# A change to a kernel

A Trainium2 kernel in Tile for eight cores. Each change is traced through the code before it is run; then its result is given, and at the end why.

## The inputs

From the reference program:

~~~python
D_MODEL = 1024
BATCH = 1
SEQ = 1024
DEPTH = 1
D_MIX = D_MODEL
POOL_WINDOWS = (2, 4, 8, 16)
POOL_GROUPS = len(POOL_WINDOWS)
POOL_CH = 64
POOL_WIDTH = POOL_GROUPS * POOL_CH
MAX_WIN = max(POOL_WINDOWS)
HGRN_WIDTH = D_MIX - POOL_WIDTH
HGRN_HEAD_DIM = 128
HGRN_HEADS = HGRN_WIDTH // HGRN_HEAD_DIM
CHUNK = 64
D_FF = 4 * D_MODEL
RMS_EPS = 1e-5
IN_WIDTH = POOL_WIDTH + 4 * HGRN_WIDTH
GRID_W = 64
NA_HEADS = 8
NA_HEAD_DIM = 64
D_ATTN = NA_HEADS * NA_HEAD_DIM
NA_KH = 8
NA_KW = 16
Q_BLOCK_W = 16
K_BLOCK_W = 2 * NA_KW
N_COL_BLOCKS = GRID_W // Q_BLOCK_W
CONV_CH = 512
CONV_K = 31
D_FF_2 = 2816
FFN_CONV_K = 3
D_IN = 3 * D_ATTN + 2 * CONV_CH + 2 * D_MODEL
EPS = 1e-6
NEG = -1e30
_drawn_inputs = setup_float32
def setup_float32(seed=0):
    out = dict(first_inputs(seed))
    for name, value in second_inputs(seed + 1).items():
        if name != "x":
            out[name + "_2"] = value
    return out
def setup_float32(seed=0):
    import zlib
    import numpy as np
    out = dict(_drawn_inputs(seed))
    spreads = {}
    factors = {'b_in_2': 7.935,
     'rpb_2': 7.892,
     'conv_dw_b_2': 8.0,
     'conv_ln_b_2': 21.567,
     'ffn_dw_b_2': 7.827,
     'conv_ln_g_2': 2.672}
    for name, (base, spread) in spreads.items():
        noise = np.random.default_rng([zlib.crc32(name.encode()), seed]).standard_normal(out[name].shape)
        drawn = base * np.exp(spread * noise) if base else spread * noise
        out[name] = __import__('jax').numpy.asarray(drawn.astype(out[name].dtype))
    for name, factor in factors.items():
        out[name] = (out[name] * factor).astype(out[name].dtype)
    return out
def setup_inputs():
    return {k: jnp.asarray(v).astype(jnp.bfloat16) for k, v in setup_float32(0).items()}
~~~

## The kernel

This version passes the check below. Parts that the changes do not touch are left out, as marked.

~~~python
import numpy as np
import concourse.bass as bass
from concourse import mybir
from concourse.libnrt import (
    TRN2_NUM_CORES_PER_NODE,
    PhysicalAddress,
    get_dma_mask_from_physical,
    logical_to_physical_core_id,
)
from concourse.kernels.custom_comms.operand import DstId, remote_transfer
BF = mybir.dt.bfloat16
F32 = mybir.dt.float32
U8 = mybir.dt.uint8
AF = mybir.ActivationFunctionType
OP = mybir.AluOpType
AX = mybir.AxisListType
DBG = None
NSEM = 18
NEG = -1e30
WSTART = [min(max(c - 2, 0), 3) for c in range(8)]
def input_shard_spec():
    a = ("core_a", "core_b", "hbm")
    return {
        "w_up": (None, None, a),
        "w_down": (None, a, None),
        "w_down_2": (None, a, None),
    }
def _p2p(tc, cc, parts, dsts_of, per):
    node = TRN2_NUM_CORES_PER_NODE
    def phys(lg, nid):
        return logical_to_physical_core_id(lg, nid, trn_type="TRN2")
    same = all(phys(l, 0) == phys(l, 1) for l in range(node))
    for arm in tc.SwitchCoreId([mybir.EngineType.Pool], n=node if same else 4 * node):
# ... lines 34 to 41 left out
        for sem, ap_fn in parts:
# ... lines 43 to 62 left out
            if trs:
                cc.remote_dma_fused(trs)
def _wait_rank0(tc, cc, sem, n, acquire):
    for arm in tc.SwitchCoreId([mybir.EngineType.Pool], n=TRN2_NUM_CORES_PER_NODE):
        if arm.logical % 8 == 0:
            cc.wait_inc(sem, n, acquire=acquire)
def _tables():
    import ml_dtypes
# ... lines 71 to 115 left out
def kernel(tc, ins, outs):
    nc = tc.nc
    out = outs[0]
    T = _tables()
    I = {k: v[0] if len(v.shape) > 1 else v for k, v in ins.items()}
    pid = nc.sync.partition_id()
    v_pid = nc.vector.partition_id()
    G = [list(range(8))]
    PE, V, S, P, SY = nc.tensor, nc.vector, nc.scalar, nc.gpsimd, nc.sync
    def const(name):
        a = T[name]
        return nc.inline_tensor(a, name="ct_" + name)
    from contextlib import ExitStack
    es = ExitStack()
    with es:
        wp = es.enter_context(tc.sbuf_pool(name="wp", bufs=1))
        cp = es.enter_context(tc.sbuf_pool(name="cp", bufs=1))
        pb = es.enter_context(tc.psum_pool(name="pb", bufs=3))
        dp = es.enter_context(tc.tile_pool(name="dp", bufs=1, space=bass.MemoryType.DRAM))
        def big(dtype=F32):
            return pb.tile([128, 1024 if dtype == F32 else 2048], dtype, name="big", tag="big", bufs=3)
        turn = [0]
        def small(dtype=F32, slot=None):
            if slot is None:
                slot = turn[0]
                turn[0] ^= 1
            return pb.tile([128, 512 if dtype == F32 else 1024], dtype, name="sm", tag="sm%d" % slot, bufs=1)
        def gate(ap, src):
            P.tensor_copy(ap, src)
        ag = cp.tile([128, 2, 8, 512], BF, name="ag")
        rs = cp.tile([128, 2, 8, 512], BF, name="rs")
        stf = cp.tile([128, 8192], BF, name="stf")
        st = stf[:, 0:6400].rearrange("p (r f) -> p r f", r=8)
        kall = stf[:, 0:4096].rearrange("p (r f) -> p r f", r=8)
        vall = stf[:, 4096:8192].rearrange("p (r f) -> p r f", r=8)
        hal = cp.tile([128, 4, 4, 16], BF, name="hal")
        P.memset(hal[:], 0.0)
        ones = cp.tile([128, 512], BF, name="ones")
        P.memset(ones[:], 1.0)
        es_mix = ExitStack()
        mp = es_mix.enter_context(tc.sbuf_pool(name="mp", bufs=1))
        xs = mp.tile([128, 1024], BF, name="xs")
        SY.dma_start(out=xs[:], in_=I["x"][bass.ds(pid * 128, 128), :])
        rows = cp.tile([84, 128], BF, name="rows")
        S.dma_start(out=rows[0:8, :], in_=I["norm_mix_g"].rearrange("(a b) -> a b", b=128))
        w1 = wp.tile([128, 8, 3584], BF, name="w1", tag="w1")
        w1src = I["w_in"].rearrange("(k p) f -> p k f", p=128)
        def lw1(lo, hi, k0=0, k1=8):
            SY.dma_start(out=w1[:, k0:k1, lo:hi], in_=w1src[:, k0:k1, lo:hi])
        ident = cp.tile([128, 128], BF, name="ident")
        S.dma_start(out=ident[:], in_=const("ident")[:, :])
        lw1(1024, 1408)
        xh = mp.tile([16, 1024], BF, name="xh")
        SY.dma_start(out=xh[:], in_=I["x"][bass.ds((pid * 128 + 1008) % 1024, 16), :])
        lw1(1408, 1792)
        seg = mp.tile([128, 768], BF, name="seg")
        S.dma_start(out=seg[:], in_=const("seg")[:, :])
        lw1(1792, 2560, 0, 4)
        lw1(1792, 2560, 4, 8)
        lm = mp.tile([128, 2, 4, 128], U8, name="lm")
        lw1(256, 640)
        lw1(640, 1024)
        vr = cp.tile([128, 1024], BF, name="vr")
        vrow = {}
        bo = mp.tile([128, 4, 128], BF, name="bo")
        bh = mp.tile([16, 4, 128], BF, name="bh")
        pw = mp.tile([128, 2, 64], BF, name="pw")
        pm = mp.tile([128, 8], F32, name="pm")
        wo = wp.tile([128, 8, 1024], BF, name="wo", tag="wo")
        wu = wp.tile([128, 8, 512], BF, name="wu", tag="mA")
        wd = wp.tile([128, 4, 1024], BF, name="wd", tag="mB")
        rows2 = cp.tile([124, 128], BF, name="rows2")
        rows3 = cp.tile([24, 128], BF, name="rows3")
        seg8 = mp.tile([128, 48], F32, name="seg8")
        V.memset(seg8[:], 1.0)
        V.memset(seg8[:].rearrange("p (h r) -> p h r", r=8)[:, :, 0:1], 0.0)
        mhalf = cp.tile([128, 8], F32, name="mhalf")
# ... lines 193 to 221 left out
        def rstd_of(dst, ss, n, scale, eps, pool):
            t = pool.tile([128, n], F32, name="rst_t", tag="rst_t%d" % n, bufs=2)
            V.tensor_scalar(out=t[:], in0=ss, scalar1=scale, scalar2=eps, op0=OP.mult, op1=OP.add)
            P.tensor_tensor(out=dst, in0=t[:], in1=mhalf[:, 0:n], op=OP.pow)
        def warm(n, ap=None):
            ps = small()
            ap = ones[:] if ap is None else ap
            for _ in range(n):
                PE.matmul(ps[:], ap[:, 0:128], ap, start=True, stop=True)
        vec = cp.tile([128, 84], F32, name="vec")
        cc = es.enter_context(
            tc.collective(replica_groups=G, shared_outs=[ag[:], rs[:], stf[:], hal[:]], sems=NSEM)
        )
        sem = cc.sems
        x1 = cp.tile([128, 1024], F32, name="x1")
        hs = cp.tile([128, 1024], BF, name="hs")
        ss6 = cp.tile([128, 16], F32, name="ss6")
        def send_ag(c, s0):
            cc.remote_dma_broadcast_einops(ag[:, c], hs[:, c * 512 : (c + 1) * 512], remote_sem=sem[s0 + c], repeat="R p f -> S p R f")
        ET = mybir.EngineType
        es_pe = ExitStack()
        es_pe.enter_context(tc.manual_schedule(engines={ET.PE, ET.Activation, ET.DVE, ET.Pool}))
        with es_mix:
            warm(12)
            ss = mp.tile([128, 2], F32, name="ss")
            sq = mp.tile([128, 1024], BF, name="sq", tag="zc")
            S.activation(sq[:], xs[:], AF.Square, accum_out=ss[:, 0:1])
            gp = small(BF)
            PE.transpose(gp[:, 0:8], rows[0:8, :], ident[0:8, 0:8])
            rx = mp.tile([128, 1], F32, name="rx")
            rstd_of(rx[:], ss[:, 0:1], 1, 1.0 / 1024, 1e-5, mp)
            V.tensor_copy(vec[:, 0:8], gp[:, 0:8])
            rxh = mp.tile([16, 1], F32, name="rxh")
            th = mp.tile([16, 1], F32, name="th")
            sqh = mp.tile([16, 1024], BF, name="sqh", tag="sp")
            xn = mp.tile([128, 1024], BF, name="xn", tag="dk", bufs=3)
            hT = mp.tile([128, 8, 128], BF, name="hT")
            for c in range(2):
                V.tensor_scalar(out=xn[:, c * 512 : (c + 1) * 512], in0=xs[:, c * 512 : (c + 1) * 512], scalar1=rx[:], scalar2=None, op0=OP.mult)
            for c in range(2):
                ps = small(BF)
                for k in range(4):
                    kk = c * 4 + k
                    PE.transpose(ps[:, k * 128 : k * 128 + 128], xn[:, kk * 128 : (kk + 1) * 128], ident[:])
                p3 = ps[:, 0:512].rearrange("p (k t) -> p k t", k=4)
                if c == 0:
                    V.tensor_tensor(out=hT[:, 0:4, :], in0=p3, in1=vec[:, 0:4].unsqueeze(2).to_broadcast([128, 4, 128]), op=OP.mult)
                else:
                    for k in range(2):
                        S.activation(hT[:, 4 + k, :], ps[:, k * 128 : (k + 1) * 128], AF.Copy, scale=vec[:, 4 + k : 5 + k])
                    V.tensor_tensor(out=hT[:, 6:8, :], in0=p3[:, 2:4], in1=vec[:, 6:8].unsqueeze(2).to_broadcast([128, 2, 128]), op=OP.mult)
            def proj_T(ps, lo, nb):
                for j in range(nb):
                    for k in range(8):
                        PE.matmul(ps[:, j * 128 : (j + 1) * 128], w1[:, k, lo + j * 128 : lo + (j + 1) * 128], hT[:, k, :], start=(k == 0), stop=(k == 7))
                return ps
            def proj(ps, lo, n, lhs=None, m=128, ks=range(8)):
                lhs = hT if lhs is None else lhs
                for c0 in range(0, n, 512):
                    c1 = min(n, c0 + 512)
                    for k in ks:
                        PE.matmul(ps[0:m, c0:c1], lhs[:, k, 0:m], w1[:, k, lo + c0 : lo + c1], start=(k == 0), stop=(k == 7))
                return ps
# ... lines 285 to 289 left out
            zc = mp.tile([128, 768], F32, name="zc", tag="zc")
            ez = mp.tile([128, 768], F32, name="ez", tag="ez")
            sp = mp.tile([128, 768], F32, name="sp", tag="sp")
            kT = mp.tile([128, 768], BF, name="kT")
            nb = mp.tile([128, 768], F32, name="nb")
            dk = mp.tile([128, 768], F32, name="dk", tag="dk", bufs=3)
            ek = mp.tile([128, 768], BF, name="ek", tag="ek", bufs=3)
            kd = mp.tile([128, 768], BF, name="kd", tag="qk", bufs=3)
            kdt = mp.tile([128, 768], BF, name="kdt")
            vt = mp.tile([128, 768], BF, name="vt")
            sts = mp.tile([128, 800], BF, name="sts")
            rem = mp.tile([128, 6], F32, name="rem")
            sc = mp.tile([128, 6, 128], BF, name="sc")
            tq = mp.tile([128, 768], F32, name="tq", tag="sp")
            qT = mp.tile([128, 768], BF, name="qT")
            qi = mp.tile([128, 768], BF, name="qi")
            eb = mp.tile([128, 768], BF, name="eb")
# ... lines 307 to 309 left out
            def dk_half(i):
                h3 = slice(3 * i, 3 * i + 3)
                V.tensor_tensor(out=dk[:, H2[i]].rearrange("p (h t) -> p h t", h=3), in0=nb3[:, h3], in1=nb3[:, h3, 127:128].to_broadcast([128, 3, 128]), op=OP.subtract)
            def kd_half(i):
                V.tensor_tensor(out=kd[:, H2[i]], in0=kT[:, H2[i]], in1=ek[:, H2[i]], op=OP.mult)
# ... lines 315 to 336 left out
            LV = (64, 32, 16, 8)
            ds, es_, qks = {}, {}, {}
            def lv_d(li):
                h = LV[li]
                n = 768 // (2 * h)
                b4 = nb[:].rearrange("p (n two h) -> p n two h", two=2, h=h)
                mid = b4[:, :, 0, h - 1 : h].to_broadcast([128, n, h])
                d = ds[li] = mp.tile([128, 768], F32, name="dk", tag="dk", bufs=3)
                d4 = d[:].rearrange("p (n two h) -> p n two h", two=2, h=h)
                P.tensor_tensor(out=d4[:, :, 1, :], in0=mid, in1=b4[:, :, 1, :], op=OP.subtract)
                P.tensor_tensor(out=d4[:, :, 0, :], in0=b4[:, :, 0, :], in1=mid, op=OP.subtract)
            def lv_e(li):
                e = es_[li] = mp.tile([128, 768], BF, name="ek", tag="ek", bufs=3)
                S.activation(e[:], ds[li][:], AF.Exp)
            def lv_k(li):
                h = LV[li]
                re = "p (n two h) -> p n two h"
                qk = qks[li] = mp.tile([128, 768], BF, name="qk", tag="qk", bufs=3)
                V.tensor_tensor(out=qk[:].rearrange(re, two=2, h=h)[:, :, 0, :], in0=kT[:].rearrange(re, two=2, h=h)[:, :, 0, :], in1=es_[li][:].rearrange(re, two=2, h=h)[:, :, 0, :], op=OP.mult)
            def lv_q(li):
                h = LV[li]
                re = "p (n two h) -> p n two h"
                V.tensor_tensor(out=qks[li][:].rearrange(re, two=2, h=h)[:, :, 1, :], in0=qT[:].rearrange(re, two=2, h=h)[:, :, 1, :], in1=es_[li][:].rearrange(re, two=2, h=h)[:, :, 1, :], op=OP.mult)
            def score(lhs, rhs):
                ps = big()
                for h in range(6):
                    PE.matmul(ps[:, h * 128 : (h + 1) * 128], lhs[:, h * 128 : (h + 1) * 128], rhs[:, h * 128 : (h + 1) * 128], start=True, stop=True)
                return ps[:].rearrange("p (h t) -> p h t", h=8)
            def blocks(p3, h):
                for p0 in range(0, 128, 2 * h):
                    S.copy(sc[p0 : p0 + h, :, p0 + h : p0 + 2 * h], p3[p0 : p0 + h, 0:6, p0 + h : p0 + 2 * h])
            def masked(p3, li):
                V.copy_predicated(out=sc[:, 0:4, :], mask=lm[:, li, 0:4, :], data=p3[:, 0:4, :])
                V.copy_predicated(out=sc[:, 4:6, :], mask=lm[:, li, 0:2, :], data=p3[:, 4:6, :])
            kdp = big(BF)
            wps = big()
            def fill(n):
                for _ in range(n):
                    PE.matmul(wps[:, 0:256], hT[:, 7, :], w1[:, 7, 1792:2048], start=True, stop=True)
# ... lines 376 to 407 left out
            hTh = mp.tile([128, 8, 16], BF, name="hTh")
# ... lines 409 to 434 left out
            hgn = mp.tile([128, 6], F32, name="hgn")
            b8 = nb[:].rearrange("p (n h) -> p n h", h=8)
            d = mp.tile([128, 768], F32, name="dk", tag="dk", bufs=3)
            P.tensor_tensor(out=d[:].rearrange("p (n h) -> p n h", h=8), in0=b8, in1=b8[:, :, 3:4].to_broadcast([128, 96, 8]), op=OP.subtract)
            cc.wait_inc(sem[0], 16, acquire=[st])
            e1 = mp.tile([128, 768], BF, name="ek", tag="ek", bufs=3)
            S.activation(e1[:], d[:], AF.Exp)
            e2 = mp.tile([128, 768], BF, name="ek", tag="ek", bufs=3)
            S.activation(e2[:], d[:], AF.Exp, scale=-1.0)
            blocks(p2, 16)
            stB = mp.tile([128, 8, 6], F32, name="stB")
            V.tensor_tensor(out=stB[:], in0=st[:, :, 774:780], in1=st[:, :, 780:786], op=OP.add)
            V.tensor_tensor(out=stB[:], in0=stB[:], in1=st[:, :, 768:774], op=OP.add)
            mB = mp.tile([128, 6, 8], F32, name="mB")
            V.tensor_tensor(out=mB[:], in0=stB[:].rearrange("p r h -> p h r"), in1=pm[:].unsqueeze(1).to_broadcast([128, 6, 8]), op=OP.mult)
            cB = mp.tile([128, 6, 8], F32, name="cB")
            V.tensor_tensor_scan(out=cB[:].rearrange("p h r -> p (h r)"), data0=seg8[:], data1=mB[:].rearrange("p h r -> p (h r)"), initial=0.0, op0=OP.mult, op1=OP.add)
            V.tensor_tensor(out=cB[:], in0=cB[:], in1=cB[:, :, 7:8].to_broadcast([128, 6, 8]), op=OP.subtract)
            wx = mp.tile([128, 6, 8], F32, name="wx")
# ... lines 454 to 457 left out
            kb = mp.tile([128, 768], BF, name="qk", tag="qk", bufs=3)
            V.tensor_tensor(out=kb[:], in0=kT[:], in1=e1[:], op=OP.mult)
            qb = mp.tile([128, 768], BF, name="qk", tag="qk", bufs=3)
            V.tensor_tensor(out=qb[:], in0=qT[:], in1=e2[:], op=OP.mult)
            yT = mp.tile([128, 8, 128], BF, name="yT")
# ... lines 463 to 466 left out
            uo = mp.tile([128, 256], BF, name="uo")
            uh = mp.tile([16, 256], BF, name="uh")
# ... lines 469 to 473 left out
            def wscale(e, r, h):
                hh = slice(h * 128, (h + 1) * 128)
                wr = wx[:, h, r : r + 1]
                if e == "a":
                    S.activation(ws[:, r, hh], st[:, r, hh], AF.Copy, scale=wr)
                elif e == "p":
                    P.tensor_scalar(out=ws[:, r, hh], in0=st[:, r, hh], scalar1=wr, scalar2=1.0, op0=OP.mult, op1=OP.mult)
                else:
                    V.tensor_scalar(out=ws[:, r, hh], in0=st[:, r, hh], scalar1=wr, scalar2=None, op0=OP.mult)
            osq = mp.tile([128, 768], BF, name="osq", tag="dk", bufs=3)
            so = mp.tile([128, 6], F32, name="so")
            ro = mp.tile([128, 6], F32, name="ro")
            tg = mp.tile([128, 768], F32, name="tg", tag="sp")
            gr = mp.tile([128, 768], F32, name="gr", tag="ez")
            yh = mp.tile([128, 768], BF, name="yh", tag="qk", bufs=3)
            EN = ("vpavpav", "vpavpap")
# ... lines 490 to 516 left out
            pT = mp.tile([128, 256], BF, name="pT")
# ... lines 518 to 523 left out
            def head_norm(i):
                s_ = H2[i]
                V.tensor_reduce(out=so[:, 3 * i : 3 * i + 3], in_=osq[:, s_].rearrange("p (h v) -> p h v", h=3), axis=AX.X, op=OP.add)
                rstd_of(ro[:, 3 * i : 3 * i + 3], so[:, 3 * i : 3 * i + 3], 3, 1.0 / 128, 4e-5, mp)
            def head_gate(i):
                yps_ = ytp[i]
                for h in range(3 * i, 3 * i + 3):
                    hh = slice(h * 128, (h + 1) * 128)
                    V.scalar_tensor_tensor(out=yh[:, hh], in0=ops[i][:, (h % 3) * 128 : (h % 3 + 1) * 128], scalar=ro[:, h : h + 1], in1=gr[:, hh], op0=OP.mult, op1=OP.mult)
                    PE.transpose(yps_[:, (h % 3) * 128 : (h % 3 + 1) * 128], yh[:, hh], ident[:])
            def gr_half(i):
                s_ = H2[i]
                V.scalar_tensor_tensor(out=gr[:, s_], in0=tg[:, s_], scalar=1.0, in1=gps[:, s_], op0=OP.add, op1=OP.mult)
# ... lines 537 to 552 left out
            def out_part(c, ks):
                for k in ks:
                    for m in range(4):
                        mb = c * 4 + m
                        PE.matmul(pso[c][:, m * 128 : (m + 1) * 128], wo[:, k, mb * 128 : (mb + 1) * 128], yT[:, k, :], start=False, stop=(k == 7), skip_group_check=True)
# ... lines 558 to 571 left out
        def store_dbg(ap):
            es2.close()
            d = es.enter_context(tc.sbuf_pool(name="dbgp", bufs=1)).tile([128, 1024], BF, name="dbg")
            n = ap.shape[1]
            P.memset(d[:], 0.0)
            V.tensor_copy(d[:, 0:n], ap)
            SY.dma_start(out=out[0][0:128, :], in_=d[:])
        es2 = ExitStack()
        if DBG == "x1":
            return store_dbg(x1[:])
        pl = es.enter_context(tc.sbuf_pool(name="pl", bufs=1, reuse_waits="tile"))
        es2 = ExitStack()
        m2 = es2.enter_context(tc.sbuf_pool(name="mM", bufs=1, reuse_waits="tile"))
        junk = pl.tile([128, 1024], BF, name="junk")
        fgB = pl.tile([128, 1024], BF, name="fgB")
        y = pl.tile([128, 1024], F32, name="y")
        S.activation(junk[:], x1[:], AF.Square, accum_out=ss6[:, 0:1])
        r1 = cp.tile([128, 1], F32, name="r1")
        rstd_of(r1[:], ss6[:, 0:1], 1, 1.0 / 1024, 1e-5, cp)
        r2 = cp.tile([128, 1], F32, name="r2")
        V.tensor_tensor(out=r2[:], in0=r1[:], in1=r1[:], op=OP.mult)
# ... lines 593 to 595 left out
        SY.dma_start(out=rows2[:], in_=I["conv_dw_w_2"].rearrange("a (b c) -> (a b) c", c=128))
        for two in range(2):
            for i in range(3):
                nn = 128 if i < 2 else 96
                rr = (two * 3 + i) * 4
                SY.dma_start(
# ... lines 602 to 608 left out
        ab = pl.tile([128, 8, 640], BF, name="ab")
        zr = ab[0:8].rearrange("p a b -> p (a b)")[:, 0:744]
        V.memset(zr, 0.0)
        rpd = dp.tile([8, 24 * 31], BF, name="rpd")
        rpw = dp.tile([1, 64 + 88 * 31 + 64], BF, name="rpw")
        SY.dma_start(out=zr[:, 4 * 31 : 19 * 31], in_=I["rpb_2"].rearrange("h a b -> h (a b)"))
        zz = pl.tile([1, 64], BF, name="zz")
# ... lines 616 to 619 left out
        w2 = wp.tile([128, 8, 3584], BF, name="w2", tag="w1")
        w2src = I["w_in_2"].rearrange("(k p) f -> p k f", p=128)
        def lw2(lo, n=512, k=8, src=None):
            for k0 in range(0, 8, k):
                gate(w2[0:1, k0, lo : lo + 1], hs[0:1, 1023:1024] if src is None else src)
                SY.dma_start(out=w2[:, k0 : k0 + k, lo : lo + n], in_=w2src[:, k0 : k0 + k, lo : lo + n])
# ... lines 626 to 631 left out
        flip = pl.tile([128, 128], BF, name="flip")
        SY.dma_start(out=flip[:], in_=const("flip")[:, :])
        am = pl.tile([128, 640], BF, name="am")
# ... lines 635 to 647 left out
        ct = pl.tile([128, 124], F32, name="ct")
        ft = pl.tile([128, 24], F32, name="ft")
        hb = pl.tile([128, 44], F32, name="hb")
        V.tensor_scalar(out=hb[:], in0=vec[:, 32:76], scalar1=0.5, scalar2=None, op0=OP.mult)
        bi = lambda c: vec[:, 32 + c : 33 + c]
        bih = lambda c: hb[:, c : c + 1]
        def agk(k, c):
            return ag[:, k // 4, c * 4 : c * 4 + 4, (k % 4) * 128 : (k % 4 + 1) * 128]
        def bcast_row(dst, p, nm):
            ps = big()
            for c in range(2):
                PE.matmul(ps[:, c * 512 : (c + 1) * 512], ones[p : p + 1, 0:128], vrow[nm][:, c * 512 : (c + 1) * 512], start=True, stop=True)
            S.copy(dst, ps[:])
# ... lines 661 to 667 left out
        dgF = pl.tile([128, 8192], BF, name="dgF")
        dgA = dgF[:, 0:7936].rearrange("p (b t f) -> p b t f", b=2, t=31)
        def dgv(b):
            if b < 2:
                return dgA[:, b]
            flat = (dg2 if b == 2 else dg3)[:]
            return flat[:, 0:3968].rearrange("p (t f) -> p t f", t=31)
        def build_diag(b, t0, t1):
            for t_ in range(t0, t1):
                (P if b < 2 else V).tensor_scalar(out=dgv(b)[:, t_, :], in0=ident[:], scalar1=ct[:, t_ * 4 + b : t_ * 4 + b + 1], scalar2=1.0, op0=OP.mult, op1=OP.mult)
        aT = m2.tile([128, 4, 1024], BF, name="aT", tag="aT")
        cc.wait_inc(sem[1], 16, acquire=[ag[:, 0]])
        cc.wait_inc(sem[2], 16, acquire=[ag[:, 1]])
        for b in range(2):
            build_diag(b, 0, 31)
        def up1(ps, j, k0, k1):
            for c in range(2):
                for k in range(k0, k1):
                    PE.matmul(ps[:, c * 512 : (c + 1) * 512], wu[:, k, j * 128 : (j + 1) * 128], agk(k, c), start=(k == 0), stop=(k == 7))
        def act1(ps, j):
            rl = junk if j % 2 else hs
            S.activation(rl[:], ps[:], AF.Relu)
            V.tensor_tensor(out=aT[:, j, :], in0=rl[:], in1=rl[:], op=OP.mult)
# ... lines 691 to 700 left out
        PIECES = ((rs[:, 0], 0, 512), (rsB[:, 0], 512, 768), (rsB[:, 1], 768, 1024))
        ev = [0]
        def evac(dst, src):
            if ev[0] % 2:
                S.copy(dst, src)
            else:
                V.tensor_copy(dst, src)
            ev[0] += 1
        def reduce_piece(i, s0, fn):
            dst, lo, hi = PIECES[i]
            cc.wait_inc(sem[s0 + i], 16, acquire=[dst])
            ps = small()
            for r in range(8):
                PE.matmul(ps[:, 0 : hi - lo], ident[:], dst[:, r, :], start=(r == 0), stop=(r == 7))
            fn(i, lo, hi, ps[:, 0 : hi - lo])
        def evac2(dst, ps):
            S.copy(dst[:, 0:512], ps[:, 0:512])
            V.tensor_copy(dst[:, 512:1024], ps[:, 512:1024])
# ... lines 719 to 733 left out
        def fin1(i, lo, hi, ps):
            cs = slice(lo, hi)
            V.scalar_tensor_tensor(out=x1[:, cs], in0=ps, scalar=r2[:], in1=x1[:, cs], op0=OP.mult, op1=OP.add)
            S.activation(junk[:, cs], x1[:, cs], AF.Square, accum_out=ss6[:, i : i + 1])
            V.tensor_tensor(out=y[:, cs], in0=x1[:, cs], in1=fgB[:, cs], op=OP.mult)
            S.activation(junk[:, cs], y[:, cs], AF.Square, accum_out=ss6[:, 3 + i : 4 + i])
        rsend = m2.tile([128, 2, 4096], BF, name="rsend", tag="rsend")
        dg2 = wp.tile([128, 4096], BF, name="dg2", tag="mA")
        dg3 = wp.tile([128, 4096], BF, name="dg3", tag="mB")
        done = [0]
        def between():
            i = done[0]
            done[0] += 1
            if i < 4:
                build_diag(2, 8 * i, min(8 * i + 8, 31))
            else:
                for j in range(2 * (i - 4), 2 * (i - 4) + 2):
                    V.tensor_tensor(out=ab[:, j, :], in0=ab[:, j, :], in1=am[:], op=OP.add)
# ... lines 752 to 755 left out
        w2g = wp.tile([128, 8, 1024], BF, name="w2g", tag="wo")
# ... lines 757 to 770 left out
        m2 = es2.enter_context(tc.sbuf_pool(name="mX", bufs=1, reuse_waits="tile"))
        sst = m2.tile([128, 2], F32, name="sst")
        V.tensor_reduce(out=sst[:], in_=ss6[:, 0:6].rearrange("p (a b) -> p a b", a=2), axis=AX.X, op=OP.add)
        tt = m2.tile([128, 2], F32, name="tt")
        V.tensor_scalar(out=tt[:], in0=sst[:], scalar1=1.0 / 1024, scalar2=None, op0=OP.mult)
        V.tensor_scalar(out=tt[:, 0:1], in0=tt[:, 0:1], scalar1=1e-5, scalar2=None, op0=OP.add)
        V.scalar_tensor_tensor(out=tt[:, 1:2], in0=tt[:, 0:1], scalar=1e-6, in1=tt[:, 1:2], op0=OP.mult, op1=OP.add)
        rr2 = m2.tile([128, 2], F32, name="rr2")
        P.tensor_tensor(out=rr2[:], in0=tt[:], in1=mhalf[:, 0:2], op=OP.pow)
        def norm_T(src, r, gc, after):
            xn = m2.tile([128, 1024], BF, name="nxn", tag="nxn", bufs=1)
            V.tensor_scalar(out=xn[:, 0:512], in0=src[:, 0:512], scalar1=r, scalar2=None, op0=OP.mult)
            S.activation(xn[:, 512:1024], src[:, 512:1024], AF.Copy, scale=r)
            for c in range(2):
                ps = small(BF)
                for k in range(4):
                    kk = c * 4 + k
                    PE.transpose(ps[:, k * 128 : k * 128 + 128], xn[:, kk * 128 : (kk + 1) * 128], ident[:])
                if c == 0:
                    V.tensor_tensor(out=hs[:, 0:512].rearrange("p (k t) -> p k t", k=4), in0=ps[:, 0:512].rearrange("p (k t) -> p k t", k=4), in1=vec[:, gc : gc + 4].unsqueeze(2).to_broadcast([128, 4, 128]), op=OP.mult)
                else:
                    for k in range(4):
                        S.activation(hs[:, (4 + k) * 128 : (5 + k) * 128], ps[:, k * 128 : (k + 1) * 128], AF.Copy, scale=vec[:, gc + 4 + k : gc + 5 + k])
                after(c)
            return xn
        norm_T(y, rr2[:, 1:2], 16, lambda c: None)
        V.tensor_scalar(out=x1[:], in0=y[:], scalar1=rr2[:, 0:1], scalar2=None, op0=OP.mult)
        if DBG == "xf":
            return store_dbg(x1[:])
        h2 = hs[:].rearrange("p (k t) -> p k t", k=8)
        def projT2(w, lo, slot=None):
            ps = small(slot=slot)
            for j in range(4):
                for k in range(8):
                    PE.matmul(ps[:, j * 128 : (j + 1) * 128], w[:, k, lo + j * 128 : lo + (j + 1) * 128], h2[:, k, :], start=(k == 0), stop=(k == 7))
            return ps
        hsd = m2.tile([128, 2, 4, 16], BF, name="hsd")
        V.memset(hsd[:], 0.0)
        biq = m2.tile([128, 4], F32, name="biq")
        V.tensor_scalar(out=biq[:], in0=vec[:, 32:36], scalar1=0.125, scalar2=None, op0=OP.mult)
        kvs = m2.tile([128, 1024], BF, name="kvs", tag="kvs")
# ... lines 812 to 825 left out
        ue = m2.tile([128, 4, 160], BF, name="ue")
        cbp = projT2(w2, 2048)
        tb = m2.tile([128, 512], F32, name="tb")
# ... lines 829 to 833 left out
        kw, vw = win[:, 0], win[:, 1]
        cc.wait_inc(sem[6], 16, acquire=[kall])
        V.tensor_copy(kw, kall[:, bass.ds(w0, 5), :])
        ca = m2.tile([128, 512], F32, name="ca")
# ... lines 838 to 851 left out
        q2 = m2.tile([128, 512], BF, name="q2")
# ... lines 853 to 858 left out
        tga = m2.tile([128, 1024], BF, name="tga")
        tgb = m2.tile([128, 1024], BF, name="tgb")
        def gates(t_, w_, lo, b0, slot=None):
            gp_ = projT2(w_, lo, slot)
            o_ = (b0 - 20) % 8 * 128
            def act():
                for j in range(4):
                    S.activation(t_[:, o_ + j * 128 : o_ + (j + 1) * 128], gp_[:, j * 128 : (j + 1) * 128], AF.Tanh, scale=0.5, bias=bih(b0 + j))
            return act
        gates(tga, w2, 2560, 20, 1)()
        cc.wait_inc(sem[7], 16, acquire=[vall])
        cc.wait_inc(sem[8], 8, acquire=[hal[:]])
        V.tensor_copy(vw, vall[:, bass.ds(w0, 5), :])
        V.tensor_copy(ue[:, :, 0:15], hal[:, 0, :, 0:15])
        V.tensor_copy(ue[:, :, 143:158], hal[:, 1, :, 0:15])
        wf = wp.tile([128, 25088], BF, name="wf", tag="w1")
        wu2 = wf[:, 0:5632].rearrange("p (k two f) -> p k two f", k=8, two=2)
        wd2 = wf[:, 5632:8704].rearrange("p (k f) -> p k f", k=3)
        wo2 = wf[:, 8704:16896].rearrange("p (k f) -> p k f", k=8)
# ... lines 878 to 885 left out
        for k0 in (0, 4):
            gate(wo2[0:1, k0, 0:1], hg)
            SY.dma_start(out=wo2[:, k0 : k0 + 4, :], in_=wo2src[:, k0 : k0 + 4, :])
        for two in range(2):
            gate(wu2[0:1, 0, two, 0:1], hg)
            SY.dma_start(
                out=wu2[:, :, two, :],
                in_=I["w_up_2"].rearrange("(k p) f -> p k f", p=128)[:, :, bass.ds(pid * 352 + two * 2816, 352)],
            )
        gate(wd2[0:1, 0, 0:1], hg)
        SY.dma_start(out=wd2[:, 0:2, :], in_=I["w_down_2"][0:256, :].rearrange("(k p) f -> p k f", p=128))
        gate(wd2[0:1, 2, 0:1], hg)
        SY.dma_start(out=wd2[0:96, 2, :], in_=I["w_down_2"][256:352, :])
        oT = m2.tile([128, 512], BF, name="oT")
        pes, dgs, pts = {}, {}, {}
        def att_s(h):
            hp, po = h // 2, 64 * (h % 2)
            ps = big()
            PE.matmul(ps[:, 0:512], flip[:], ab[:, h, 0:512], start=True, stop=False)
            PE.matmul(ps[:, 512:640], flip[:], ab[:, h, 512:640], start=True, stop=False)
            qh2 = q2[po : po + 64, hp * 128 : (hp + 1) * 128]
            PE.matmul(ps[:, 0:512], qh2, kw[po : po + 64, 0:4, hp * 128 : (hp + 1) * 128], start=False, stop=True)
            PE.matmul(ps[:, 512:640], qh2, kw[po : po + 64, 4, hp * 128 : (hp + 1) * 128], start=False, stop=True)
            mx = m2.tile([128, 1], F32, name="mx", tag="mx", bufs=3)
            V.tensor_reduce(out=mx[:], in_=ps[:, 0:640], axis=AX.X, op=OP.max, negate=True)
            pe_ = m2.tile([128, 640], BF, name="pe_", tag="pe_", bufs=2)
            sm = m2.tile([128, 1], F32, name="sme", tag="sme", bufs=3)
            S.activation(pe_[:], ps[:, 0:640], AF.Exp, bias=mx[:], accum_out=sm[:])
            pes[h] = (pe_, sm)
        def att_d(h):
            pe_, sm = pes[h]
            rc = m2.tile([128, 1], F32, name="rc", tag="rc", bufs=3)
            V.reciprocal(rc[:], sm[:])
            dg = m2.tile([128, 128], BF, name="dg", tag="dg", bufs=3)
            V.tensor_scalar(out=dg[:], in0=ident[:], scalar1=rc[:], scalar2=None, op0=OP.mult)
            dgs[h] = dg
        def att_t(h):
            pe_, dg = pes[h][0], dgs[h]
            pt = big()
            for s_ in range(5):
                PE.matmul(pt[:, s_ * 128 : (s_ + 1) * 128], pe_[:, s_ * 128 : (s_ + 1) * 128], dg[:], start=True, stop=True)
            ptb = m2.tile([128, 640], BF, name="ptb", tag="ptb", bufs=2)
            S.copy(ptb[:, 0:384], pt[:, 0:384])
            V.tensor_copy(ptb[:, 384:640], pt[:, 384:640])
            pts[h] = ptb
        pso_ = [None]
        def att_o(h):
            hp, po = h // 2, 64 * (h % 2)
            if po == 0:
                pso_[0] = small(slot=1)
            for s_ in range(5):
                PE.matmul(pso_[0][po : po + 64, 0:128], vw[:, s_, h * 64 : h * 64 + 64], pts[h][:, s_ * 128 : (s_ + 1) * 128], start=(s_ == 0), stop=(s_ == 4))
            if po:
                evac(oT[:, hp * 128 : (hp + 1) * 128], pso_[0][:, 0:128])
        cvt = []
        def conv_steps():
            cvt.append(small(slot=0))
            cvp = cvt[0]
            for b in range(4):
                bs = slice(b * 128, (b + 1) * 128)
                PE.matmul(cvp[:, bs], ones[96:97, 0:128], vrow["conv_dw_b_2"][:, bs], start=True, stop=False)
                yield
                for t_ in range(31):
                    PE.matmul(cvp[:, bs], ue[:, b, t_ : t_ + 128], dgv(b)[:, t_, :], start=False, stop=(t_ == 30))
                    yield
        cg = conv_steps()
        def conv(n):
            for _ in range(n):
                next(cg, None)
        us = m2.tile([128, 512], BF, name="us")
        lnv = {}
        def ln_a():
            bst = m2.tile([128, 6], F32, name="bst")
            cvp = cvt[0]
            V.bn_stats(out=bst[:], in_=cvp[:, 0:512])
            mv = m2.tile([128, 2], F32, name="mv")
            V.bn_aggr(out=mv[:], in_=bst[:])
            rl_ = m2.tile([128, 1], F32, name="rl_")
            rstd_of(rl_[:], mv[:, 1:2], 1, 1.0, 1e-6, m2)
            lnv["mr"] = mv, rl_
        def ln_x():
            cvp = cvt[0]
            mv, rl_ = lnv["mr"]
            xl = m2.tile([128, 512], BF, name="xl")
            V.tensor_scalar(out=xl[:], in0=cvp[:, 0:512], scalar1=mv[:, 0:1], scalar2=rl_[:], op0=OP.subtract, op1=OP.mult)
            lnv["xl"] = xl
        def ln_b():
# ... lines 973 to 976 left out
            yl = m2.tile([128, 512], F32, name="yl", tag="tb")
            tl = m2.tile([128, 512], F32, name="tl", tag="ca")
# ... lines 979 to 993 left out
        mg = m2.tile([128, 1024], BF, name="mg", tag="nxn")
        m1 = m2.tile([128, 1024], BF, name="m1", tag="kvs")
        def na(k):
            for j in range(8):
                PE.matmul(psn[:, j * 128 : (j + 1) * 128], wna[:, k, j * 128 : (j + 1) * 128], oT[:, k * 128 : (k + 1) * 128], start=(k == 0 and j % 4 == 0), stop=(k == 3), skip_group_check=True)
        for h in range(8):
# ... lines 1000 to 1020 left out
            else:
                gb()
                na(2)
                psc = big()
                for j in range(8):
                    for k in range(4):
# ... lines 1027 to 1029 left out
        CS = [slice(0, 512), slice(512, 1024)]
        for cs in CS:
            V.scalar_tensor_tensor(out=m1[:, cs], in0=tgb[:, cs], scalar=1.0, in1=psc[:, cs], op0=OP.add, op1=OP.mult)
        for cs in CS:
            V.scalar_tensor_tensor(out=mg[:, cs], in0=tga[:, cs], scalar=1.0, in1=psn[:, cs], op0=OP.add, op1=OP.mult)
            V.tensor_tensor(out=mg[:, cs], in0=mg[:, cs], in1=m1[:, cs], op=OP.add)
        for c in range(2):
            xp = small(slot=c)
            cs = CS[c]
            for k in range(8):
                PE.matmul(xp[:], mg[:, k * 128 : (k + 1) * 128], wo2[:, k, cs], start=(k == 0), stop=(k == 7))
            V.scalar_tensor_tensor(out=x1[:, cs], in0=xp[:], scalar=0.5, in1=x1[:, cs], op0=OP.mult, op1=OP.add)
            S.activation(junk[:, cs], x1[:, cs], AF.Square, accum_out=ss6[:, 8 + c : 9 + c])
        warm(8)
        es_pe.close()
        if DBG == "x3":
            return store_dbg(x1[:])
        V.tensor_tensor(out=ss6[:, 10:11], in0=ss6[:, 8:9], in1=ss6[:, 9:10], op=OP.add)
        r3 = m2.tile([128, 1], F32, name="r3")
        rstd_of(r3[:], ss6[:, 10:11], 1, 1.0 / 1024, 1e-6, m2)
        xn3 = norm_T(x1, r3[:], 24, lambda c: send_ag(c, 9))
        warm(4, xn3[:, 0:512])
        es2.close()
        es2 = ExitStack()
        m2 = es.enter_context(tc.sbuf_pool(name="m3", bufs=1, reuse_waits="tile"))
        warm(7, hs[:, 512:1024])
        cc.wait_inc(sem[9], 16, acquire=[ag[:, 0]])
        cc.wait_inc(sem[10], 16, acquire=[ag[:, 1]])
        a2 = m2.tile([128, 3, 1024], BF, name="a2", tag="aT")
        NB = (128, 128, 96)
        SEQ6 = [(0, 0), (0, 1), (1, 0), (2, 0), (1, 1)]
        def up2(ps, i, two, k0, k1):
            nn = NB[i]
            for c in range(2):
                for k in range(k0, k1):
                    PE.matmul(ps[0:nn, c * 512 : (c + 1) * 512], wu2[:, k, two, i * 128 : i * 128 + nn], agk(k, c), start=(k == 0), stop=(k == 7))
        cvs = {}
        def conv2(ps, i, two):
            nn = NB[i]
            rr = (two * 3 + i) * 4
            tap = lambda n_: ft[0:nn, rr + n_ : rr + n_ + 1]
            cv_ = m2.tile([128, 1024], F32, name="cv_", tag="cv_", bufs=3)
            S.activation(cv_[0:nn, :], ps[0:nn, :], AF.Identity, scale=tap(1), bias=tap(3))
            V.scalar_tensor_tensor(out=cv_[0:nn, 1:1024], in0=ps[0:nn, 0:1023], scalar=tap(0), in1=cv_[0:nn, 1:1024], op0=OP.mult, op1=OP.add)
            V.scalar_tensor_tensor(out=cv_[0:nn, 0:1023], in0=ps[0:nn, 1:1024], scalar=tap(2), in1=cv_[0:nn, 0:1023], op0=OP.mult, op1=OP.add)
            if two == 0:
                ge = m2.tile([128, 1024], BF, name="ge", tag="ge", bufs=2)
                S.activation(ge[0:nn, :], cv_[0:nn, :], AF.Gelu)
                cvs[i] = ge
            else:
                for c in range(2):
                    cs = slice(c * 512, (c + 1) * 512)
                    (P if i < 2 else V).tensor_tensor(out=a2[0:nn, i, cs], in0=cvs[i][0:nn, cs], in1=cv_[0:nn, cs], op=OP.mult)
        pss = [big() for _ in range(3)]
        for n_ in range(3):
            up2(pss[n_], *SEQ6[n_], 0, 4)
        for n_ in range(3):
            up2(pss[n_], *SEQ6[n_], 4, 8)
            conv2(pss[n_], *SEQ6[n_])
            if n_ == 1:
                for c in range(2):
                    ps = small()
                    PE.matmul(ps[:], ones[32:33, 0:128], vrow["norm_f_g_2"][:, c * 512 : (c + 1) * 512], start=True, stop=True)
                    S.copy(fgB[:, c * 512 : (c + 1) * 512], ps[:])
        for n_ in range(3, 5):
            ps = big()
            up2(ps, *SEQ6[n_], 0, 8)
            conv2(ps, *SEQ6[n_])
        sg = [small(slot=0), small(slot=1)]
        nn, tap = NB[2], lambda n_: ft[0 : NB[2], 20 + n_ : 21 + n_]
        cv_ = m2.tile([128, 1024], F32, name="cv_", tag="cv_", bufs=3)
        for c in range(2):
            for k in range(8):
                PE.matmul(sg[c][0:nn, :], wu2[:, k, 1, 256 : 256 + nn], agk(k, c), start=(k == 0), stop=(k == 7))
        for c in range(2):
            p_, o_ = sg[c][0:nn, :], cv_[0:nn, c * 512 : (c + 1) * 512]
            S.activation(o_, p_, AF.Identity, scale=tap(1), bias=tap(3))
            V.scalar_tensor_tensor(out=o_[:, 1:512], in0=p_[:, 0:511], scalar=tap(0), in1=o_[:, 1:512], op0=OP.mult, op1=OP.add)
            V.scalar_tensor_tensor(out=o_[:, 0:511], in0=p_[:, 1:512], scalar=tap(2), in1=o_[:, 0:511], op0=OP.mult, op1=OP.add)
        V.scalar_tensor_tensor(out=cv_[0:nn, 511:512], in0=sg[1][0:nn, 0:1], scalar=tap(2), in1=cv_[0:nn, 511:512], op0=OP.mult, op1=OP.add)
        V.scalar_tensor_tensor(out=cv_[0:nn, 512:513], in0=sg[0][0:nn, 511:512], scalar=tap(0), in1=cv_[0:nn, 512:513], op0=OP.mult, op1=OP.add)
        for c in range(2):
            cs = slice(c * 512, (c + 1) * 512)
            (V, P)[c].tensor_tensor(out=a2[0:nn, 2, cs], in0=cvs[2][0:nn, cs], in1=cv_[0:nn, cs], op=OP.mult)
        def mm2(ps, j, lo, hi, k0, k1):
            for k in range(k0, k1):
                nn = NB[k]
                PE.matmul(ps, a2[0:nn, k, j * 128 : (j + 1) * 128], wd2[0:nn, k, lo:hi], start=(k == 0), stop=(k == 2))
        def down2(i, s0):
# ... lines 1119 to 1121 left out
            flat = dgF[:, lo * 8 : hi * 8]
            def part(j0, ps, k0, k1):
                for j in range(j0, j0 + n):
                    mm2(ps[:, (j - j0) * w : (j - j0 + 1) * w], j, lo, hi, k0, k1)
# ... lines 1126 to 1147 left out
        def fin2(i, lo, hi, ps):
            cs = slice(lo, hi)
            V.tensor_tensor(out=x1[:, cs], in0=ps, in1=x1[:, cs], op=OP.add)
            S.activation(junk[:, cs], x1[:, cs], AF.Square, accum_out=ss6[:, i : i + 1])
            V.tensor_tensor(out=y[:, cs], in0=x1[:, cs], in1=fgB[:, cs], op=OP.mult)
# ... lines 1153 to 1160 left out
        sf = m2.tile([128, 1], F32, name="sf")
        V.tensor_reduce(out=sf[:], in_=ss6[:, 0:3], axis=AX.X, op=OP.add)
        rf = m2.tile([128, 1], F32, name="err")
        rstd_of(rf[:], sf[:], 1, 1.0 / 1024, 1e-6, m2)
        xo = m2.tile([128, 1024], BF, name="xo")
        V.tensor_scalar(out=xo[:, 0:512], in0=y[:, 0:512], scalar1=rf[:], scalar2=None, op0=OP.mult)
# ... lines 1167 to 1169 left out
        _p2p(tc, cc, [part_q(q) for q in range(4)], lambda r: [0], 8)
        for q in range(4):
            _wait_rank0(tc, cc, sem[14 + q], 64, [agq[:, q]])
            SY.dma_start(out=out[0].rearrange("(r p) f -> p r f", p=128)[:, :, q * 256 : (q + 1) * 256], in_=agq[:, q])
~~~

## The check

Each version is built for the chip and then run in the instruction-level simulator with its race detector on. The run must end, and the outputs must be finite and agree with the reference within bounds. A version can fail by a data race, a semaphore race, a deadlock, NaN or inf, wrong values, a read of memory that it has not written, or a refusal by the build. The simulator fills memory that was never written with NaN and refuses most reads of bytes that still belong to an earlier tile. Tile gives a tile its slot at its first write; tiles of one tag take their slots in the order in which the code first writes them, while other ready work may be reordered; a deadlock over slots is found when the kernel is built.

## Change 1, to the kernel above

~~~diff
--- before.py
+++ after.py
@@ -15,7 +15,7 @@
 OP = mybir.AluOpType
 AX = mybir.AxisListType
 DBG = None
-NSEM = 18
+NSEM = 19
 NEG = -1e30
 WSTART = [min(max(c - 2, 0), 3) for c in range(8)]
 def input_shard_spec():
@@ -150,6 +150,8 @@
         vall = stf[:, 4096:8192].rearrange("p (r f) -> p r f", r=8)
         hal = cp.tile([128, 4, 4, 16], BF, name="hal")
         P.memset(hal[:], 0.0)
+        y = cp.tile([128, 1024], F32, name="y")
+        ra = y[:, 0:512].bitcast(BF).rearrange("p (r t) -> p r t", r=8)
         ones = cp.tile([128, 512], BF, name="ones")
         P.memset(ones[:], 1.0)
         es_mix = ExitStack()
@@ -230,7 +232,7 @@
                 PE.matmul(ps[:], ap[:, 0:128], ap, start=True, stop=True)
         vec = cp.tile([128, 84], F32, name="vec")
         cc = es.enter_context(
-            tc.collective(replica_groups=G, shared_outs=[ag[:], rs[:], stf[:], hal[:]], sems=NSEM)
+            tc.collective(replica_groups=G, shared_outs=[ag[:], rs[:], stf[:], hal[:], ra], sems=NSEM)
         )
         sem = cc.sems
         x1 = cp.tile([128, 1024], F32, name="x1")
@@ -255,7 +257,7 @@
             th = mp.tile([16, 1], F32, name="th")
             sqh = mp.tile([16, 1024], BF, name="sqh", tag="sp")
             xn = mp.tile([128, 1024], BF, name="xn", tag="dk", bufs=3)
-            hT = mp.tile([128, 8, 128], BF, name="hT")
+            hT = y[:, 512:1024].bitcast(BF).rearrange("p (k t) -> p k t", k=8)
             for c in range(2):
                 V.tensor_scalar(out=xn[:, c * 512 : (c + 1) * 512], in0=xs[:, c * 512 : (c + 1) * 512], scalar1=rx[:], scalar2=None, op0=OP.mult)
             for c in range(2):
@@ -584,7 +586,6 @@
         m2 = es2.enter_context(tc.sbuf_pool(name="mM", bufs=1, reuse_waits="tile"))
         junk = pl.tile([128, 1024], BF, name="junk")
         fgB = pl.tile([128, 1024], BF, name="fgB")
-        y = pl.tile([128, 1024], F32, name="y")
         S.activation(junk[:], x1[:], AF.Square, accum_out=ss6[:, 0:1])
         r1 = cp.tile([128, 1], F32, name="r1")
         rstd_of(r1[:], ss6[:, 0:1], 1, 1.0 / 1024, 1e-5, cp)
@@ -897,6 +898,12 @@
         gate(wd2[0:1, 2, 0:1], hg)
         SY.dma_start(out=wd2[0:96, 2, :], in_=I["w_down_2"][256:352, :])
         oT = m2.tile([128, 512], BF, name="oT")
+        x1b = m2.tile([128, 1024], BF, name="x1b")
+        P.tensor_scalar(out=x1b[:], in0=x1[:], scalar1=2.0, scalar2=1.0, op0=OP.mult, op1=OP.mult)
+        hgf = m2.tile([128, 8], F32, name="hgf")
+        V.tensor_scalar(out=hgf[:], in0=vec[:, 24:32], scalar1=0.5, scalar2=None, op0=OP.mult)
+        eps6 = m2.tile([128, 1], F32, name="eps6")
+        V.memset(eps6[:], 1e-6)
         pes, dgs, pts = {}, {}, {}
         def att_s(h):
             hp, po = h // 2, 64 * (h % 2)
@@ -1033,41 +1040,81 @@
         for cs in CS:
             V.scalar_tensor_tensor(out=mg[:, cs], in0=tga[:, cs], scalar=1.0, in1=psn[:, cs], op0=OP.add, op1=OP.mult)
             V.tensor_tensor(out=mg[:, cs], in0=mg[:, cs], in1=m1[:, cs], op=OP.add)
+        xq = [small(slot=0), small(slot=1)]
+        def outq(c, k0, k1):
+            for m in range(4):
+                mb = c * 4 + m
+                ms = slice(m * 128, (m + 1) * 128)
+                if k0 < 0:
+                    PE.matmul(xq[c][:, ms], x1b[:, mb * 128 : (mb + 1) * 128], ident[:], start=(m == 0), stop=False, skip_group_check=True)
+                for k in range(max(k0, 0), k1):
+                    PE.matmul(xq[c][:, ms], wo2[:, k, mb * 128 : (mb + 1) * 128], mg[:, k * 128 : (k + 1) * 128], start=False, stop=(k == 7), skip_group_check=True)
+        outq(0, -1, 0)
+        outq(1, -1, 0)
+        wps = big()
+        for _ in range(4):
+            PE.matmul(wps[:, 0:512], ident[:], ones[:], start=True, stop=True)
+        outq(0, 0, 4)
+        outq(1, 0, 4)
+        sqT = m2.tile([128, 1024], BF, name="sqT", tag="kvs")
         for c in range(2):
-            xp = small(slot=c)
-            cs = CS[c]
-            for k in range(8):
-                PE.matmul(xp[:], mg[:, k * 128 : (k + 1) * 128], wo2[:, k, cs], start=(k == 0), stop=(k == 7))
-            V.scalar_tensor_tensor(out=x1[:, cs], in0=xp[:], scalar=0.5, in1=x1[:, cs], op0=OP.mult, op1=OP.add)
-            S.activation(junk[:, cs], x1[:, cs], AF.Square, accum_out=ss6[:, 8 + c : 9 + c])
-        warm(8)
+            outq(c, 4, 8)
+            hc = hs[:, c * 512 : (c + 1) * 512]
+            for m in range(2):
+                S.activation(hc[:, m * 128 : (m + 1) * 128], xq[c][:, m * 128 : (m + 1) * 128], AF.Copy, scale=hgf[:, c * 4 + m : c * 4 + m + 1])
+            V.tensor_tensor(out=hc[:, 256:512].rearrange("p (k t) -> p k t", k=2), in0=xq[c][:, 256:512].rearrange("p (k t) -> p k t", k=2), in1=hgf[:, c * 4 + 2 : c * 4 + 4].unsqueeze(2).to_broadcast([128, 2, 128]), op=OP.mult)
+            send_ag(c, 9)
+            S.activation(sqT[:, c * 512 : (c + 1) * 512], xq[c][:], AF.Square, scale=0.5)
+        xp = big()
+        for k in range(8):
+            PE.matmul(xp[:, 0:512], mg[:, k * 128 : (k + 1) * 128], wo2[:, k, 0:512], start=(k == 0), stop=(k == 7))
+        rp = big()
+        for k in range(8):
+            PE.matmul(rp[:, 0:128], ones[:, 0:128], sqT[:, k * 128 : (k + 1) * 128], start=(k == 0), stop=(k == 7))
+        lr = m2.tile([128, 128], F32, name="lr")
+        S.activation(lr[:], rp[:, 0:128], AF.Ln, scale=1.0 / 1024, bias=eps6[:])
+        rb = m2.tile([128, 128], BF, name="rb")
+        S.activation(rb[:], lr[:], AF.Exp, scale=-0.5)
+        cc.remote_dma_broadcast_einops(ra, rb[:], remote_sem=sem[18], repeat="R p f -> S p R f")
+        for k in range(8):
+            PE.matmul(xp[:, 512:1024], mg[:, k * 128 : (k + 1) * 128], wo2[:, k, 512:1024], start=(k == 0), stop=(k == 7))
+        for cs in CS:
+            V.scalar_tensor_tensor(out=x1[:, cs], in0=xp[:, cs], scalar=0.5, in1=x1[:, cs], op0=OP.mult, op1=OP.add)
+        warm(4)
         es_pe.close()
-        if DBG == "x3":
-            return store_dbg(x1[:])
-        V.tensor_tensor(out=ss6[:, 10:11], in0=ss6[:, 8:9], in1=ss6[:, 9:10], op=OP.add)
-        r3 = m2.tile([128, 1], F32, name="r3")
-        rstd_of(r3[:], ss6[:, 10:11], 1, 1.0 / 1024, 1e-6, m2)
-        xn3 = norm_T(x1, r3[:], 24, lambda c: send_ag(c, 9))
-        warm(4, xn3[:, 0:512])
         es2.close()
         es2 = ExitStack()
         m2 = es.enter_context(tc.sbuf_pool(name="m3", bufs=1, reuse_waits="tile"))
-        warm(7, hs[:, 512:1024])
         cc.wait_inc(sem[9], 16, acquire=[ag[:, 0]])
         cc.wait_inc(sem[10], 16, acquire=[ag[:, 1]])
+        cc.wait_inc(sem[18], 16, acquire=[ra])
+        agS = stf[:].rearrange("p (a r f) -> p a r f", a=2, r=8)
+        def scale_ag(E, c):
+            E.tensor_tensor(
+                out=agS[:, c].rearrange("p r (k t) -> p r k t", k=4),
+                in0=ag[:, c].rearrange("p r (k t) -> p r k t", k=4),
+                in1=ra.unsqueeze(2).to_broadcast([128, 8, 4, 128]),
+                op=OP.mult,
+            )
+        def ags(k, c):
+            return agS[:, k // 4, c * 4 : c * 4 + 4, (k % 4) * 128 : (k % 4 + 1) * 128]
         a2 = m2.tile([128, 3, 1024], BF, name="a2", tag="aT")
         NB = (128, 128, 96)
         SEQ6 = [(0, 0), (0, 1), (1, 0), (2, 0), (1, 1)]
-        def up2(ps, i, two, k0, k1):
+        def up2(ps, i, two, k0, k1, src=agk):
             nn = NB[i]
             for c in range(2):
                 for k in range(k0, k1):
-                    PE.matmul(ps[0:nn, c * 512 : (c + 1) * 512], wu2[:, k, two, i * 128 : i * 128 + nn], agk(k, c), start=(k == 0), stop=(k == 7))
+                    PE.matmul(ps[0:nn, c * 512 : (c + 1) * 512], wu2[:, k, two, i * 128 : i * 128 + nn], src(k, c), start=(k == 0), stop=(k == 7))
         cvs = {}
-        def conv2(ps, i, two):
+        def conv2(ps, i, two, scaled=False):
             nn = NB[i]
             rr = (two * 3 + i) * 4
             tap = lambda n_: ft[0:nn, rr + n_ : rr + n_ + 1]
+            if not scaled:
+                u_ = m2.tile([128, 1024], F32, name="u_", tag="u_", bufs=2)
+                V.tensor_tensor(out=u_[0:nn, :], in0=ps[0:nn, :], in1=y[0:nn, 0:512].bitcast(BF), op=OP.mult)
+                ps = u_
             cv_ = m2.tile([128, 1024], F32, name="cv_", tag="cv_", bufs=3)
             S.activation(cv_[0:nn, :], ps[0:nn, :], AF.Identity, scale=tap(1), bias=tap(3))
             V.scalar_tensor_tensor(out=cv_[0:nn, 1:1024], in0=ps[0:nn, 0:1023], scalar=tap(0), in1=cv_[0:nn, 1:1024], op0=OP.mult, op1=OP.add)
@@ -1085,6 +1132,9 @@
             up2(pss[n_], *SEQ6[n_], 0, 4)
         for n_ in range(3):
             up2(pss[n_], *SEQ6[n_], 4, 8)
+            if n_ == 0:
+                scale_ag(V, 0)
+                scale_ag(P, 1)
             conv2(pss[n_], *SEQ6[n_])
             if n_ == 1:
                 for c in range(2):
@@ -1093,14 +1143,14 @@
                     S.copy(fgB[:, c * 512 : (c + 1) * 512], ps[:])
         for n_ in range(3, 5):
             ps = big()
-            up2(ps, *SEQ6[n_], 0, 8)
-            conv2(ps, *SEQ6[n_])
+            up2(ps, *SEQ6[n_], 0, 8, ags if n_ == 4 else agk)
+            conv2(ps, *SEQ6[n_], n_ == 4)
         sg = [small(slot=0), small(slot=1)]
         nn, tap = NB[2], lambda n_: ft[0 : NB[2], 20 + n_ : 21 + n_]
         cv_ = m2.tile([128, 1024], F32, name="cv_", tag="cv_", bufs=3)
         for c in range(2):
             for k in range(8):
-                PE.matmul(sg[c][0:nn, :], wu2[:, k, 1, 256 : 256 + nn], agk(k, c), start=(k == 0), stop=(k == 7))
+                PE.matmul(sg[c][0:nn, :], wu2[:, k, 1, 256 : 256 + nn], ags(k, c), start=(k == 0), stop=(k == 7))
         for c in range(2):
             p_, o_ = sg[c][0:nn, :], cv_[0:nn, c * 512 : (c + 1) * 512]
             S.activation(o_, p_, AF.Identity, scale=tap(1), bias=tap(3))
~~~

### Trace

1. The diff in order.
 - `NSEM` goes from 18 to 19, adding index 18.
 - `y` (F32, 4096 bytes per partition) moves from pool `pl` to `cp`. `ra` is its first half seen as bf16 `[128, 8, 128]` and joins `shared_outs`.
 - `hT` becomes the second half of `y`, also bf16 `[128, 8, 128]`, and its `mp` tile of 2048 bytes goes away.
 - `x1b`, `hgf` and `eps6` are new in `mX`.
 - The output projection becomes transposed (`xq`, slots sm0 and sm1) plus an untransposed `xp` (tag big). `sqT` (tag kvs), `lr` and `rb` are new, with a broadcast on `sem[18]`.
 - The final `norm_T`, `r3` and two `warm` calls go.
 - A wait on `sem[18]` is added. `agS` over `stf`, `scale_ag`, `ags` and `u_` (two buffers) are new.
 - `up2` and `conv2` get a source and a `scaled` flag.

2. Semaphores. The final pieces use `sem[14 + q]`, so 14 to 17; index 18 collides with no printed user. `send_ag` still uses `s0 + c`, so 9 and 10, each awaited once for 16. The `ra` broadcast has the same form as the `ag` one, and its wait is also 16. Each is sent once per core, so no second round can fill the count.

3. Views of `y`. 512 fp32 become 1024 bf16: 8 by 128 for `ra`, 8 by 128 for `hT`. The uses `hT[:, 0:4, :]`, `hT[:, 4 + k, :]` and `lhs[:, k, 0:m]` index an access pattern as well as a tile. `hT` is written by V and S before `proj_T` and `fill` read it. The later local write is `V.tensor_tensor(out=y[:, cs], ...)` in `fin1`, in the same tile, so Tile orders it after the PE reads of `hT`.

4. Can a peer's `rb` land in `ra` while this core still reads `y[:, 0:512]`? The last local reads are the V half of `norm_T(y, ...)` and `V.tensor_scalar(out=x1[:], in0=y[:], ...)`. A peer sends `rb` only after its attention, which follows `cc.wait_inc(sem[6], 16, acquire=[kall])` and the `vall` wait. Those need this core's K and V, made from `hs` after `norm_T`. The x1 read stands before `hsd`, `biq` and the K/V work in V's queue, and the engine sections are under `manual_schedule`; VectorE is strict FIFO. Lines 812 to 825, which fill and send `kvs`, are left out, so the exact V link to that send is unseen. The printed order puts the read before the whole K/V stage.

5. Does `ra` receive a stray local write before its use? Between `x1[:] = y * rr2` and `fin2`, the printed lines write nothing to `y`. `fin2` writes `y[:, cs]` only after reduced pieces that depend on every core's `a2`, hence after the `conv2` reads of `ra`. No further broadcast targets `ra`.

6. PSUM accumulation of `xq`. For each c, the identity matmul at m=0 has `start=True`, clearing the bank's bits. m=1..3 have `start=False`, find clear bits and overwrite. Then k=0..3 and k=4..7 add. The Trainium skill's PSUM page gives this as a valid idiom for disjoint columns under one `first_mm`. No other start falls in sm0 or sm1 before the evacuation: `wps`, `xp` and `rp` are of tag big. Closed.

7. Values. `x1b` is 2·x1 and `x1b_block.T @ ident` gives channel by token; `wo2[:, k, mb].T @ mg[:, k]` gives the same layout. So `xq` is twice the new residual. `hgf` carries 0.5·gain, so `hs` is x·g. `sqT` uses scale 0.5 before Square, giving x². `rp` sums 8 blocks over 128 partitions by `ones`, and every output row holds the token sum. `Exp(-0.5·Ln(sum/1024 + 1e-6))` is the reciprocal root. A token's scale commutes with `wu2`, so multiplying `ps` afterwards is right, and it precedes the conv taps. Rounding of 2·x1 to bf16 is of the size the old bf16 `xn` already had.

8. Column order. `agk` takes ranks c·4 to c·4+3, so column r·128+t is token t of rank r. `y[0:nn, 0:512].bitcast(BF)` flattens `ra` in that same order. For n_=4, `ags` is already scaled and `conv2(..., True)` skips `u_`; the `sg` matmuls also use `ags`. No block is scaled twice or missed: n_=0,1,2,3 scale in `conv2`.

9. Operand legality. `u_` reads one PSUM tensor and one SBUF tensor on V. `scale_ag(P, 1)` touches only SBUF. `ra.unsqueeze(2)` broadcast gives `[128, 8, 4, 128]`, matching both others. `stf` is overwritten after the V copies of `kall` and `vall` under the same tile; all remote writes there were awaited on 6 and 7. The definition of `agq` is left out. If it lies in `ag` or `stf`, a peer's final send still follows its reduction of this core's down product, which follows the PE reads of `ags`.

10. Slots. `sqT` takes tag kvs after `m1`, last read by the `mg` adds, which precede all `outq(.., 0, 4)` matmuls. The `big` tag has three slots: `psn`, `psc`, then `wps`. `xp` and `rp` take slots of finished tiles. In m3 `u_` turns over two slots, each freed by the taps. No cycle appears.

11. Space. Printed `wp`: 57344 + 16384 + 8192 + 8192 = 90112. Printed `cp` with `y` is about 64576 and `pl` about 33184. Printed m3: 6144 + 12288 + 4096 + 8192 + 2048 = 32768, together about 220640. That is above 212992 (208 KiB) and below 229376 (224 KiB). The Trainium skill's SBUF page puts the usable part near 208 KiB.

12. Testing that figure on the passing code: `mX` prints about 24384 of the 25120 left under 208 KiB, without `win` (2·5·512 bf16 = 10240 if its own tile) or the other unseen tiles. `mp` prints about 59400 of 62400, without `ws` (10752 if its own). Either both are views of older buffers or the build reserves less than 16 KiB. Both definitions are left out, so the effective limit cannot be formed. At 224 KiB m3 has some 8.7 KB spare. This stays the main open risk.

13. Weighing. Semaphores, accumulation, scaling algebra and token order close on printed lines. The riskiest new access is the remote write into `ra`, closed by the `sem[6]` and `sem[7]` waits. The added 8 KB of `u_` could lead the build to refuse for space, and that would be met first. The forecast is a pass, with a refusal over space as the main alternative.

Verdict before the run: it passes the check (chance of passing: 62 in 100).

### Result

The version was refused by the build.

~~~text
ValueError: Not enough space for pool "mX" with 26.625 kb per partition, max_allocated=0 in MemoryType.SB. There was 24.375 kb per partition left
Pool allocated at kernel.py:885
~~~

## Trying a fix

The message gives pool "mX" a need of 26.625 kb (27264 bytes) against 24.375 kb (24960) left: 2304 too many. The change adds `x1b` 2048, `lr` 512, `rb` 256, and `hgf` and `eps6` at 32 each; it drops only `r3`. The first edit that overfills the pool is `x1b`. The bytes `y[:, 512:1024]`, idle between the x1 product and `fin2`, hold it exactly; `lr` fits the finished `yl` slot, tag "tb". That leaves 24704. Pool "m3" starts from the same place and has the same slip: its `a2`, `cv_`, `ge` and `xo` take 24576, so `u_` with 8192 cannot fit. The slots "mA" and "mB" of `wp`, 8192 each, are likely free once the convolution has read `dg2` and `dg3`.

~~~diff
--- before.py
+++ after.py
@@ -899,5 +899,5 @@
         SY.dma_start(out=wd2[0:96, 2, :], in_=I["w_down_2"][256:352, :])
         oT = m2.tile([128, 512], BF, name="oT")
-        x1b = m2.tile([128, 1024], BF, name="x1b")
+        x1b = y[:, 512:1024].bitcast(BF)
         P.tensor_scalar(out=x1b[:], in0=x1[:], scalar1=2.0, scalar2=1.0, op0=OP.mult, op1=OP.mult)
         hgf = m2.tile([128, 8], F32, name="hgf")
@@ -1072,5 +1072,5 @@
         for k in range(8):
             PE.matmul(rp[:, 0:128], ones[:, 0:128], sqT[:, k * 128 : (k + 1) * 128], start=(k == 0), stop=(k == 7))
-        lr = m2.tile([128, 128], F32, name="lr")
+        lr = m2.tile([128, 128], F32, name="lr", tag="tb")
         S.activation(lr[:], rp[:, 0:128], AF.Ln, scale=1.0 / 1024, bias=eps6[:])
         rb = m2.tile([128, 128], BF, name="rb")
@@ -1113,5 +1113,5 @@
             tap = lambda n_: ft[0:nn, rr + n_ : rr + n_ + 1]
             if not scaled:
-                u_ = m2.tile([128, 1024], F32, name="u_", tag="u_", bufs=2)
+                u_ = wp.tile([128, 1024], F32, name="u_", tag=("mA", "mB")[(i + two) % 2])
                 V.tensor_tensor(out=u_[0:nn, :], in0=ps[0:nn, :], in1=y[0:nn, 0:512].bitcast(BF), op=OP.mult)
                 ps = u_
~~~

`mX` falls by 2560 bytes to 24704 of 24960, and `m3` loses the 8192 of `u_`. Tile orders the `x1b` write after the read of `y` and before the `fin2` writes, and each `u_` after the last reads of its slot. The risks are left-out uses of `dg2`, `dg3` or `y`, small unseen tiles in `m3`, and a remote-ordering or value fault that the refusal hid. The printed lines show none, so a pass is likelier than not. Chance of passing: 72 in 100.

The patched version passed the check.

The run confirms that the patched version builds and passes in the simulator; it was not run on a chip. The patch cures the shortage. The `u_` hunk was not tested alone, so a refusal of `m3` is not proven, and "likely free" rested on left-out lines. It gives up an overlap: `(i + two) % 2` sends the second and third `u_` both to `mB`, so the third waits for the second's taps.

## Why change 1 failed

The rule that decides is that a pool's whole request must fit what the open pools leave; the message states it. Small tiles appear to be rounded up to 32 bytes, a padding inferred from the match of the sums.

Before the change the printed `mX` tiles, `r3` left out, came to 24384, so the pool fitted with a little to spare. Moving `y` from `pl` to `cp` gives nothing back, since both stay open beside `mX`.

On a chip. The build refuses this version, so no program exists and nothing reaches a chip.

The trace in hindsight. Step 12 went wrong. It had "24384 of the 25120 left under 208 KiB" for `mX`, but that figure leaves out the tiles this change adds to the pool. It was tested as the passing code's total and the additions were never put on. With them the sum is above its own 25120. The printed tile shapes sufficed.

It then supposed that the limit might lie above 208 KiB because `win` might need bytes of its own. The printed tiles fitted without that, and the room left was only 160 bytes below the step's figure.

Step 11's sum for `m3` was sound and pointed to a likely second shortage, which the patched version no longer has. Step 13 named `u_` as the possible refusal, so it had the kind of fault but the wrong pool as first.

Step 13 also closed the writes into `ra` by "the `sem[6]` and `sem[7]` waits". By default `cc.wait_inc` executes nothing; later accesses to `kall` and `vall` wait. The copies into `kw` and `vw` are such accesses and the attention reads them, so the order rests on those copies. Step 13 called it closed although step 4 had left part of that link unseen.

Step 9's "all remote writes there were awaited on 6 and 7" leaves out `st`, a view of the same `stf`, whose count is declared on `sem[0]`. This slip has no part in the refusal.

To carry over. When a change adds tiles to a pool that is nearly full, add their bytes to that pool's printed total, and do the same for each pool that later takes its place. Moving a tile between two pools that are open together frees nothing, unless it goes into a slot that the other pool already has, as `u_` does in the patch.
